# A change to a kernel

A Trainium2 kernel in raw Bass. Each change is traced through the code before it is run; then its result is given, and at the end why.

## The inputs

From the reference program:

~~~python
D_MODEL = 1024
BATCH = 1
SEQ = 256
DEPTH = 2
N_HEADS_ATTN = 8
HEAD_DIM = 64
N_KV_GROUPS = 2
HEADS_PER_GROUP = N_HEADS_ATTN // N_KV_GROUPS
D_ATTN = N_HEADS_ATTN * HEAD_DIM
D_KV = N_KV_GROUPS * HEAD_DIM
D_CONV = D_MODEL - D_ATTN
CONV_WIDTH = 3
CMP_BLOCK = 32
CMP_STRIDE = 16
CMP_OVERLAP = CMP_BLOCK // CMP_STRIDE
CMP_HIDDEN = 256
SEL_BLOCK = 64
SEL_RATIO = SEL_BLOCK // CMP_STRIDE
N_SELECT = 16
WINDOW = 512
Q_BLOCK = 128
ROPE_THETA = 500000.0
ROPE_DIM = HEAD_DIM // 4
D_FF = 2816
N_GATES = 3 * N_HEADS_ATTN
D_IN_PROJ = D_ATTN + 6 * D_KV + N_GATES + 3 * D_CONV
EPS = 1e-6
NEG_INF = -1e30
FORCE_SCORE = 1e9
MAX_POS_OFFSET = 1024
SCALE = 1.0 / math.sqrt(HEAD_DIM)
DEPTH_2 = 1
GRID_W = 64
CTX_LEN = 256
N_MOD = 6
F_GROUPS = 8
F_GROUP_DIM = 128
F_WIDTH = F_GROUPS * F_GROUP_DIM
D_INNER = 2 * D_MODEL
N_HEADS = D_INNER // HEAD_DIM
N_GROUPS = 4
HEADS_PER_GROUP_2 = N_HEADS // N_GROUPS
D_STATE = 128
BC_WIDTH = N_GROUPS * D_STATE
CONV_K = 5
CHUNK = 128
def setup_inputs(seed=0):
    out = dict(first_inputs(seed))
    for name, value in second_inputs(seed + 1).items():
        if name != "x":
            out[name + "_2"] = value
    return out
def setup_inputs(seed=0):
    import zlib
    import numpy as np
    out = dict(_drawn_inputs(seed))
    spreads = {}
    factors = {'cmp_pe_k': 8.0,
     'cmp_pe_v': 3.398,
     'ctx_2': 8.0,
     'c_ctx_2': 6.061,
     'b_mod_2': 3.707,
     'norm1_w_2': 7.136,
     'norm2_w_2': 3.548,
     'conv_b_2': 8.0,
     'd_skip_2': 64.0,
     'ssd_norm_w_2': 8.0,
     'b_router_2': 8.0,
     'b_gate_up_2': 8.0,
     'b_down_2': 42.027}
    for name, (base, spread) in spreads.items():
        noise = np.random.default_rng([zlib.crc32(name.encode()), seed]).standard_normal(out[name].shape)
        drawn = base * np.exp(spread * noise) if base else spread * noise
        out[name] = __import__('jax').numpy.asarray(drawn.astype(out[name].dtype))
    for name, factor in factors.items():
        out[name] = (out[name] * factor).astype(out[name].dtype)
    return out
~~~

## The kernel

This version passes the check below. Parts that the changes do not touch are left out, as marked.

~~~python
import numpy as np
import concourse.bass as bass
from concourse import mybir
F32 = mybir.dt.float32
F32R = mybir.dt.float32r
I32 = mybir.dt.int32
U32 = mybir.dt.uint32
ALU = mybir.AluOpType
ACT = mybir.ActivationFunctionType
AX = mybir.AxisListType
P = 128
SEQ = 256
MT = SEQ // P
D = 1024
KD = D // P
# ... lines 16 to 148 left out
    at, off = {}, 0
    for k, v in c.items():
        at[k] = (off, v.shape[1])
        off += v.shape[1]
    return at, np.concatenate([v.astype(np.float32) for v in c.values()], axis=1)
# ... lines 154 to 175 left out
        self.before, self.turn = before, before.turn + 1 if before else 1
class Kernel:
# ... lines 178 to 183 left out
        self.bank = [nc.alloc_psum_tensor(f"bank{i}", [P, 512], F32) for i in range(8)]
# ... lines 185 to 204 left out
        at = self.nc.sbuf_base
# ... lines 206 to 263 left out
        sp, at, up = self.nc.sync, self.s.at, self.s.up
# ... lines 265 to 278 left out
        act, at, up = self.nc.scalar, self.s.at, self.s.up
# ... lines 280 to 290 left out
        dve, at, up = self.nc.vector, self.s.at, self.s.up
# ... lines 292 to 315 left out
        pe, at, up = self.nc.tensor, self.s.at, self.s.up
# ... lines 317 to 332 left out
        pe, at, up = self.nc.tensor, self.s.at, self.s.up
# ... lines 334 to 355 left out
        act, at, up = self.nc.scalar, self.s.at, self.s.up
# ... lines 357 to 362 left out
        pool, at, up = self.nc.gpsimd, self.s.at, self.s.up
# ... lines 364 to 369 left out
        pool, at, up = self.nc.gpsimd, self.s.at, self.s.up
# ... lines 371 to 376 left out
        act, at, up = self.nc.scalar, self.s.at, self.s.up
# ... lines 378 to 381 left out
        dve, at, up = self.nc.vector, self.s.at, self.s.up
# ... lines 383 to 386 left out
        pe, at, up = self.nc.tensor, self.s.at, self.s.up
# ... lines 388 to 399 left out
        act, at, up = self.nc.scalar, self.s.at, self.s.up
# ... lines 401 to 412 left out
        dve, at, up = self.nc.vector, self.s.at, self.s.up
# ... lines 414 to 429 left out
        pe, at, up = self.nc.tensor, self.s.at, self.s.up
# ... lines 431 to 438 left out
        act, at, up = self.nc.scalar, self.s.at, self.s.up
# ... lines 440 to 450 left out
        dve, at, up = self.nc.vector, self.s.at, self.s.up
# ... lines 452 to 463 left out
        act, at, up = self.nc.scalar, self.s.at, self.s.up
# ... lines 465 to 472 left out
        pool, at, up = self.nc.gpsimd, self.s.at, self.s.up
# ... lines 474 to 480 left out
        dve, at, up = self.nc.vector, self.s.at, self.s.up
# ... lines 482 to 504 left out
        at = self.layer * N_LAYER_COLS + LAYER_COLS[name][0]
# ... lines 506 to 515 left out
        pe, at, up = self.nc.tensor, self.s.at, self.s.up
# ... lines 517 to 546 left out
        act, at, up = self.nc.scalar, self.s.at, self.s.up
# ... lines 548 to 588 left out
        dve, at, up = self.nc.vector, self.s.at, self.s.up
# ... lines 590 to 627 left out
    def ffn(self, st, before, pre, post_row, last_ffn=False):
        self.ffn_views()
        self.st, self.last_ffn = st, last_ffn
        self.before, self.gain = before, self.gain_of(pre)
# ... lines 632 to 637 left out
        act, at, up = self.nc.scalar, self.s.at, self.s.up
# ... lines 639 to 650 left out
        dve, at, up, last = self.nc.vector, self.s.at, self.s.up, self.s.last
# ... lines 652 to 694 left out
        at = [0]
# ... lines 696 to 718 left out
        at[0] = scratch
# ... lines 720 to 729 left out
        pool, at, up = self.nc.gpsimd, self.s.at, self.s.up
# ... lines 731 to 757 left out
        pe, at, up, bank = self.nc.tensor, self.s.at, self.s.up, self.bank
# ... lines 759 to 775 left out
        pe, at, up, bank = self.nc.tensor, self.s.at, self.s.up, self.bank
# ... lines 777 to 789 left out
        pe, at, up = self.nc.tensor, self.s.at, self.s.up
# ... lines 791 to 802 left out
        pe, at, up = self.nc.tensor, self.s.at, self.s.up
# ... lines 804 to 821 left out
        pe, at, up, bank, ident = self.nc.tensor, self.s.at, self.s.up, self.bank, self.ident
# ... lines 823 to 887 left out
        pe, at = self.nc.tensor, self.s.at
# ... lines 889 to 892 left out
        pe, at = self.nc.tensor, self.s.at
# ... lines 894 to 898 left out
        pe, at, up = self.nc.tensor, self.s.at, self.s.up
# ... lines 900 to 922 left out
        pe, at, up, bank = self.nc.tensor, self.s.at, self.s.up, self.bank
# ... lines 924 to 934 left out
        pe, at, up = self.nc.tensor, self.s.at, self.s.up
# ... lines 936 to 942 left out
        pe, at, up, bank = self.nc.tensor, self.s.at, self.s.up, self.bank
# ... lines 944 to 953 left out
        pe, at, up, bank = self.nc.tensor, self.s.at, self.s.up, self.bank
# ... lines 955 to 963 left out
        pe, at, up = self.nc.tensor, self.s.at, self.s.up
# ... lines 965 to 971 left out
        pe, at, up = self.nc.tensor, self.s.at, self.s.up
# ... lines 973 to 977 left out
        pe, at, up, bank = self.nc.tensor, self.s.at, self.s.up, self.bank
# ... lines 979 to 994 left out
        pe, at, up, bank = self.nc.tensor, self.s.at, self.s.up, self.bank
# ... lines 996 to 1008 left out
        dve, at, up = self.nc.vector, self.s.at, self.s.up
# ... lines 1010 to 1014 left out
        dve, at, up = self.nc.vector, self.s.at, self.s.up
# ... lines 1016 to 1022 left out
        act, at, up = self.nc.scalar, self.s.at, self.s.up
# ... lines 1024 to 1040 left out
        act, at = self.nc.scalar, self.s.at
# ... lines 1042 to 1047 left out
        act, at, up = self.nc.scalar, self.s.at, self.s.up
# ... lines 1049 to 1053 left out
        act, at, up, bank = self.nc.scalar, self.s.at, self.s.up, self.bank
# ... lines 1055 to 1124 left out
        act, at, up = self.nc.scalar, self.s.at, self.s.up
# ... lines 1126 to 1134 left out
        dve, at, up = self.nc.vector, self.s.at, self.s.up
# ... lines 1136 to 1144 left out
        dve, at, up = self.nc.vector, self.s.at, self.s.up
# ... lines 1146 to 1154 left out
        dve, at, up, last = self.nc.vector, self.s.at, self.s.up, self.s.last
# ... lines 1156 to 1173 left out
        dve, at, up = self.nc.vector, self.s.at, self.s.up
# ... lines 1175 to 1182 left out
        dve, at, up, last, bank = self.nc.vector, self.s.at, self.s.up, self.s.last, self.bank
# ... lines 1184 to 1278 left out
        dve, at, up = self.nc.vector, self.s.at, self.s.up
# ... lines 1280 to 1285 left out
        dve, at, up = self.nc.vector, self.s.at, self.s.up
# ... lines 1287 to 1291 left out
        dve, at, up, last, att = self.nc.vector, self.s.at, self.s.up, self.s.last, self.att
# ... lines 1293 to 1307 left out
        dve, at, up, last, att = self.nc.vector, self.s.at, self.s.up, self.s.last, self.att
# ... lines 1309 to 1322 left out
        dve.tensor_tensor(s3, s3, coef.unsqueeze(2).broadcast_to([P, 16, NCP]), ALU.mult).then_inc(*up("cmp_p", st))
    def pool_conv(self, st):
        pool, at, up, last = self.nc.gpsimd, self.s.at, self.s.up, self.s.last
        pool.wait_ge(*at("dma_cw", st))
        pool.wait_ge(*at("dma_shift", st, 2, 1))
        for n, un in ((2, self.u), (1, self.u1), (0, self.u2)):
            for m in range(MT):
                pool.tensor_tensor(un[:, m, :], un[:, m, :], self.cw[:, n, :], ALU.mult).then_inc(*up("conv_tap"))
        for m in range(MT):
            for other in (self.u1, self.u2):
                pool.wait_ge(*last("conv_tap"))
                pool.tensor_tensor(self.u[:, m, :], self.u[:, m, :], other[:, m, :], ALU.add).then_inc(
                    *(up("conv_tap", st) if m and other is self.u2 else up("conv_tap")))
    def dve_conv_gate(self, st):
        dve, at, up = self.nc.vector, self.s.at, self.s.up
        dve.wait_ge(*at("conv_tap", st))
        dve.wait_ge(*at("z", st, 5, 1))
        dve.tensor_tensor(self.u, self.u, self.bg, ALU.mult).then_inc(*up("conv", st))
    def mixer(self, st, before, post_row, conv_row):
        self.mixer_views()
        self.before = before
        self.z_done, self.xc_done, self.bg_done = [None] * 4, [None] * 2, [None] * 2
        self.mod_at = 6 * self.layer
        self.pool_mixer(st, before, post_row, conv_row)
        self.pe_mixer(st)
        self.act_mixer(st)
        self.dve_mixer(st)
    def second_views(self):
        def w(off, *dims):
            return view(self.work, off, *dims)
        def wr(off, *dims):
            return view(self.work_r, off, *dims)
        cat2, arr2 = packed(constants_2())
        n2 = arr2.shape[1]
        self.consts2, self.cols2 = w(1024, n2), w(1024 + n2, N_COLS_2)
        self.con = {k: self.consts2[:, a:a + n] for k, (a, n) in cat2.items()}
        self.col2 = {k: self.cols2[:, a:a + n] for k, (a, n) in COLS_2.items()}
        at = 1024 + n2 + N_COLS_2
        self.gain1, self.gain2 = w(at, 2, KD), w(at + 2 * KD, KD)
        self.ident_r, self.neg_r = wr(at + 3 * KD, P), [wr(at + 3 * KD + (1 + d) * P, P) for d in range(2)]
        self.base = 3072
        assert at + 3 * KD + 3 * P <= self.base
        self.g1, self.g2 = self.row, self.cols
        self.ctx = w(20480, MT, D)
        self.src = [w(14336, KD, SEQ), w(16384, KD, SEQ)]
        self.hx = [wr(14336, KD, SEQ), wr(16384, KD, SEQ)]
        self.h_st = [w(3072 + d * D_INNER, D_INNER) for d in range(2)]
        self.X = w(7168, MT, D_INNER)
        self.xw_c = [[w(7168 + (2 * d + t) * 512, 512) for t in range(MT)] for d in range(2)]
        self.x1s = w(9216, MT, D)
        self.acc = [w(11264 + i * SEQ, SEQ) for i in range(3)]
        self.T = [{k: w(12032 + 128 * i, MT, 2, NH2) for i, k in enumerate(("dt", "dA", "acs", "dX"))},
                  {k: w(12544 + 128 * i, MT, 2, NH2)
                   for i, k in enumerate(("dt", "dA", "acs", "dX", "d_in", "d_all", "nb"))}]
        self.a_neg, self.tmp2 = w(13440, 2 * NH2), w(13504, 128)
        self.xw = w(13632, 512)
        self.Xc = [w(18432 + i * D, MT, 512) for i in range(2)]
        self.Bc = [w(20480 + d * D, MT, BC) for d in range(2)]
        self.y = w(18432, MT, D_INNER)
        self.yo, self.cbT = w(22528, 512), [w(23040 + i * P, P) for i in range(2)]
        self.dec = [w(11264 + i * 512, 4, P) for i in range(2)]
        self.B = w(0, 2, BC)
        self.BT = [view(self.xf, d * 2048, NG2, SEQ) for d in range(2)]
        self.CT = [view(self.xf, d * 2048 + 1024, NG2, SEQ) for d in range(2)]
        self.z = self.ring[2][:, :].rearrange("p (m n) -> p m n", m=MT)
        self.U = [self.row, self.cols]
        self.conv_w = self.col2["conv_w"].rearrange("p (b i) -> p b i", i=6)
        four = w(11264, 4 * SEQ + 2 * P)
        self.four = four
        self.cs_t = four[:, 0:4 * SEQ].rearrange("p (m n) -> p m n", m=MT)
        self.c_d, self.s_d = four[:, 4 * SEQ:4 * SEQ + P], four[:, 4 * SEQ + P:4 * SEQ + 2 * P]
        self.gates2 = [self.xf[:, j * 2048:(j + 1) * 2048].rearrange("p (m n) -> p m n", m=MT) for j in range(2)]
        self.AB = w(7168, 8, 2 * SEQ)
        self.uT = [wr(3072 + j * 2048, KD, SEQ) for j in range(2)]
        self.yT = [wr(7168, 2 * KD, SEQ), wr(14336, 2 * KD, SEQ)]
        self.mix = w(18432, MT, D)
        self.mixT = self.uT
        self.ob = w(14336, MT, D)
        self.blocks = [("Bc", d, j, 16 + 4 * d + j) for d in range(2) for j in range(4)]
        self.blocks += [("Xc", g, j, 4 * g + j) for g in range(NG2) for j in range(4)]
# ... lines 1403 to 1408 stand in the diff
            n = 1 if u % 2 else 2
            self.pieces.append(range(p, p + n))
            p += n
        assert p == 24
    def pool_context(self):
        pool, up, t = self.nc.gpsimd, self.s.up, self.t
        pool.dma_start(self.consts2, t["consts2"]).then_inc(*up("dma_second"))
        pool.dma_start(self.cols2, t["cols2"]).then_inc(*up("dma_second", 0))
        pool.dma_start(self.ctx, t["ctx"].rearrange("(m p) d -> p m d", p=P)).then_inc(*up("dma_ctx", 0))
        self.pool_rstd("ctx", 2)
    def act_context_norm(self):
        act, at, up = self.nc.scalar, self.s.at, self.s.up
        act.wait_ge(*at("dma_ctx", 0))
        act.wait_ge(*self.s.last("sum_sq"))
        self.act_rstd("ctx", self.ctx, D, 2)
        act.wait_ge(*at("dma_second", 0))
        for src, dst in ((self.ident, self.ident_r), (self.con["neg_f"], self.neg_r[0]), (self.con["neg_b"], self.neg_r[1])):
            i = act.copy(dst, src)
        i.then_inc(*up("masks", 0))
    def dve_gains(self):
        dve, at, up = self.nc.vector, self.s.at, self.s.up
        dve.wait_ge(*at("dma_second", 0))
        dve.wait_ge(*at("mod_added", 11))
        for i in range(2):
            dve.scalar_tensor_tensor(self.gain1[:, i], self.mod_T[:, 1, :, i], 1.0, self.col2["norm1"], ALU.add,
                                     ALU.mult).then_inc(*up("mod_T"))
        dve.scalar_tensor_tensor(self.gain2, self.mod_T[:, 4, :, 0], 1.0, self.col2["norm2"], ALU.add,
                                 ALU.mult).then_inc(*up("mod_T", 0))
    def pe_turn_whole(self, st, src, waits):
        pe, at, up = self.nc.tensor, self.s.at, self.s.up
        for w in waits:
            pe.wait_ge(*at(*w))
        for q in range(KD // 2):
            for k in (0, 1):
                for m in range(MT):
                    tr = pe.transpose(self.bank[4 + q][:, k * SEQ + m * P:k * SEQ + (m + 1) * P],
                                      src[:, m, (2 * q + k) * P:(2 * q + k + 1) * P], self.ident)
            tr.then_inc(*up("turned", st, q))
    def act_turn_even(self, st, gain, shift, dst):
        act, at, up = self.nc.scalar, self.s.at, self.s.up
        for q in (0, 2):
            act.wait_ge(*at("turned", st, q))
            for j in (0, 1):
                k = 2 * q + j
                act.activation(dst[:, k, :], self.bank[4 + q][:, j * SEQ:(j + 1) * SEQ], ACT.Identity,
                               scale=gain[:, k:k + 1], bias=shift[:, k:k + 1]).then_inc(*up("turn_even", st, k))
    def dve_turn_odd(self, st, gain, shift, dst):
        dve, at, up = self.nc.vector, self.s.at, self.s.up
        dve.wait_ge(*at("mod_T", 0))
        for q in (1, 3):
            dve.wait_ge(*at("turned", st, q))
            for j in (0, 1):
                k = 2 * q + j
                dve.tensor_scalar(dst[:, k, :], self.bank[4 + q][:, j * SEQ:(j + 1) * SEQ], gain[:, k:k + 1],
                                  shift[:, k:k + 1], ALU.mult, ALU.add).then_inc(*up("turn_odd", st, k))
    def pe_context_turned(self):
        self.pe_turn_whole("ctx", self.ctx, [("scaled0", "ctx"), ("scaled1", "ctx"), ("hT_lo", self.st, 9),
                                             ("hT_lo", self.st, 10)])
    def act_context_turned(self):
        self.nc.scalar.wait_ge(*self.s.at("mod_T", 0))
        self.act_turn_even("ctx", self.gain1[:, 1], self.mod_T[:, 0, :, 1], self.src[0])
    def dve_context_turned(self):
        self.dve_turn_odd("ctx", self.gain1[:, 1], self.mod_T[:, 0, :, 1], self.src[0])
    def conv_src(self, n):
        return self.src[0] if n < 24 else self.src[1]
    def conv_turns(self, n):
        return self.blocks[n][0] != "C"
    def conv_at(self, n):
        return self.freed_at(self.conv_chunk[n]) if self.blocks[n][2] == 3 else self.s.at("conv_mm", n)
    def pe_conv(self, n):
        pe, at, up, bank = self.nc.tensor, self.s.at, self.s.up, self.bank
        kind, a, j, block = self.blocks[n]
        if j == 0:
            self.conv_now = self.pe_take_raw()
        ch, w = self.conv_now
        self.conv_chunk[n] = ch.c
        pe.wait_ge(*(at("tap", n - 2) if n >= 2 else at("hout", self.before, 0, n)))
        for k in range(KD):
            mm = pe.matmul(bank[n % 2][:, 0:SEQ], w[:, k, j * P:(j + 1) * P], self.conv_src(n)[:, k, :],
                           start=(k == 0), stop=(k == KD - 1))
# ... lines 1489 to 1492 left out
        pe, at, up = self.nc.tensor, self.s.at, self.s.up
        kind, a, j, block = self.blocks[n]
        pe.wait_ge(*at("conv_silu", n))
        before = [i for i in range(n) if i % 2 == n % 2 and self.conv_turns(i)]
# ... lines 1497 to 1502 left out
        act, at, up = self.nc.scalar, self.s.at, self.s.up
# ... lines 1504 to 1510 left out
        act, at, up = self.nc.scalar, self.s.at, self.s.up
# ... lines 1512 to 1524 left out
        dve, at, up, last = self.nc.vector, self.s.at, self.s.up, self.s.last
# ... lines 1526 to 1548 left out
        pe, at, up, bank = self.nc.tensor, self.s.at, self.s.up, self.bank
# ... lines 1550 to 1557 left out
        act, at, up, last = self.nc.scalar, self.s.at, self.s.up, self.s.last
# ... lines 1559 to 1568 left out
        act, at, up = self.nc.scalar, self.s.at, self.s.up
# ... lines 1570 to 1583 left out
        dve, at, up, last = self.nc.vector, self.s.at, self.s.up, self.s.last
# ... lines 1585 to 1594 left out
        dve, at, up, last = self.nc.vector, self.s.at, self.s.up, self.s.last
# ... lines 1596 to 1609 left out
        dve, at, up = self.nc.vector, self.s.at, self.s.up
# ... lines 1611 to 1620 left out
        pe, at, up = self.nc.tensor, self.s.at, self.s.up
# ... lines 1622 to 1633 left out
        act, at, up = self.nc.scalar, self.s.at, self.s.up
# ... lines 1635 to 1638 left out
        dve, at, up = self.nc.vector, self.s.at, self.s.up
# ... lines 1640 to 1743 left out
    def pe_unit(self, u):
# ... lines 1745 to 1755 left out
        for half in range(2):
            if u:
                pe.wait_ge(*at("dec_exp", u - 1, half))
            pe.matmul(bank[2 + half][:, :].rearrange("p (h l) -> p h l", h=4), self.ident_r, spread(self.neg_r[d], 1, 4),
# ... lines 1760 to 2068 left out
        pool.dma_start(self.four, self.t["fourier"]).then_inc(*up("dma_four", 0))
        for m in range(MT):
            sq, r = self.stat[:, 20 + 2 * m:22 + 2 * m], self.stat[:, 24 + m:25 + m]
            pool.wait_ge(*at("sum_sq", "y", m, 1))
            pool.tensor_scalar(r, sq[:, 0:1], sq[:, 1:2], EPS, ALU.add, ALU.add).then_inc(*up("mean_sq", "y", m))
            pool.wait_ge(*at("mean_sq", "y", m))
            pool.tensor_tensor(r, r, self.stat[:, 62:63], ALU.pow).then_inc(*up("rstd", "y", m))
    def pe_second(self):
        self.pe_projections()
        for u in range(16):
            self.pe_unit(u)
        self.pe_dense()
    def act_second(self):
        self.act_projections()
        self.act_split(1)
        for u in range(16):
            self.act_unit(u)
        self.act_dense()
    def dve_second(self):
        self.dve_projections()
        self.dve_split(1)
        for u in range(16):
            self.dve_unit(u)
        self.dve_dense()
    def pool_second(self):
        self.pool_projections()
        self.pool_dense()
    def second(self, before):
        self.before = before
        self.conv_chunk, self.dt_chunk, self.piece_done = {}, {}, {}
        self.gate_done2 = {}
        self.first_piece = self.act_half
        self.pool_second()
        self.pe_second()
        self.act_second()
        self.dve_second()
    def moe_views(self):
        at = [self.base]
        slot5 = WORK - CHUNK - 256
        def take(*dims):
            v = view(self.work, at[0], *dims)
            at[0] += int(np.prod(dims))
            assert at[0] <= slot5, at[0]
            return v
        self.slots = [*(r[:, :] for r in self.ring), self.split_f[:, 0:CHUNK], self.split_f[:, CHUNK:2 * CHUNK],
                      self.work[:, slot5:slot5 + CHUNK]]
        self.h2T = view(self.xf, 0, KD, SEQ)
        ew = ROUNDS * N_EXP + 1
        self.xs, self.squares, self.gate, self.silu = take(MT, D), take(D), take(512), take(512)
        self.bias, self.b_down = take(2 * D), take(D)
        self.xg, self.a, self.aT, self.yb = take(KD, SLOTS), take(512), take(4, 2, SLOTS), take(512)
        self.Pm, self.PW, self.PT, self.sel = take(MT, SLOTS), take(MT, 2 * SLOTS), take(MT * P), take(SLOTS)
        self.rank, self.weight = take(MT, ew), take(MT, ew)
        assert at[0] <= 13632
        at[0] = 14336
        self.end, self.WT, self.W4, self.by_group = take(MT, D), take(MT * P), take(MT, TOP_K, N_EXP), take(SEQ)
        self.M, self.W, self.eq = take(MT, N_EXP), take(MT, N_EXP), take(MT, TOP_K, N_EXP)
        self.top, self.idx_f, self.ew = take(MT, 8), take(MT, 8), take(MT, 8)
        self.sums, self.over, self.logits = take(8), take(4), take(MT, N_EXP)
        self.idx_u = take(MT, 8).bitcast(U32)
    def pool_router(self):
        pool, at, up, t = self.nc.gpsimd, self.s.at, self.s.up, self.t
        pool.wait_ge(*at("mix_turned", 1, 1))
        pool.dma_start(self.b_down[0:N_EXP, :], t["b_down"]).then_inc(*up("dma_b_down", 0))
        pool.dma_start(self.bias[0:N_EXP, :], t["b_gate_up"]).then_inc(*up("dma_bias", 0))
        pool.memset(self.yb, 0.0).then_inc(*up("zeros"))
        pool.memset(self.PT, 0.0).then_inc(*up("zeros"))
        pool.memset(self.rank, -1000.0).then_inc(*up("zeros"))
        pool.memset(self.weight, 0.0).then_inc(*up("zeros", 0))
        for m in range(MT):
            self.pool_rstd_of("h2", 0, m)
    def pe_shift(self):
        pe, at, up = self.nc.tensor, self.s.at, self.s.up
        w_r = self.col2["w_router"].rearrange("p (k n) -> p k n", k=KD)
        pe.wait_ge(*at("mix_lo", 0, 0))
        for k in range(KD):
            mm = pe.matmul(self.bank[4][:, 0:N_EXP], self.mod_T[:, 3, k, 0:1].broadcast_to([P, P]), w_r[:, k, :],
                           start=(k == 0), stop=(k == KD - 1))
        mm.then_inc(*up("shift_mm", 0))
    def dve_shift(self):
# ... lines 2149 to 2154 stand in the diff
        for m in range(MT):
            for h in range(2):
                pe.wait_ge(*at("x_new", "second", m, h))
                for k in range(4):
# ... lines 2159 to 2164 stand in the diff
            pe.wait_ge(*at("turn_odd", "h2", h))
        for kk in range(2):
            for j in range(4):
                mm = pe.matmul(bank[0][32 * j:32 * j + 32, 0:SEQ], w_r[:, 2 * j + kk, :], self.h2T[:, 2 * j + kk, :],
                               start=(kk == 0), stop=(kk == 1))
        mm.then_inc(*up("logits_T", 0))
        pe.wait_ge(*at("route", "by_group"))
        for m in range(MT):
# ... lines 2173 to 2178 stand in the diff
        pe.matmul(bank[2][:, 32:64], con["ones"], M[:, 0, :], start=False, stop=True).then_inc(*up("counts", 0))
        pe.matmul(bank[3][:, 0:64], con["ones"], flat(M), start=True, stop=True).then_inc(*up("counts", 1))
    def pe_b_down(self):
        pe, at, up, bank = self.nc.tensor, self.s.at, self.s.up, self.bank
        pe.wait_ge(*at("route", "W"))
        for m in range(MT):
            tr = pe.transpose(bank[2][0:N_EXP, m * P:(m + 1) * P], self.W[:, m, :], self.ident)
        tr.then_inc(*up("W_turned", 0))
        pe.wait_ge(*at("dma_b_down", 0))
        pe.wait_ge(*at("WT", 0))
        for m in range(MT):
            for h in range(2):
                mm = pe.matmul(bank[4 + 2 * m + h][:, :], self.WT[0:N_EXP, m * P:(m + 1) * P],
                               self.b_down[0:N_EXP, h * 512:(h + 1) * 512], start=True, stop=False)
        pe.wait_ge(*at("dma_bias", 0))
        pe.wait_ge(*at("zeros", 0))
    def act_router(self):
        act, at, up, last, bank = self.nc.scalar, self.s.at, self.s.up, self.s.last, self.bank
        for h in range(2):
            act.wait_ge(*at("turned", "h2", 0, h))
            for k in range(4):
                i = act.activation(self.h2T[:, 4 * h + k, 0:P], bank[4 + h][:, k * P:(k + 1) * P], ACT.Identity,
                                   scale=self.gain2[:, 4 * h + k:4 * h + k + 1])
            i.then_inc(*up("turn_even", "h2", h))
        for m in range(MT):
            act.wait_ge(*at("x_new", "second", m, 1))
            if m:
                act.wait_ge(*at("sum_sq", "h2", 0))
            act.activation(self.squares, self.x[:, m, :], ACT.Square, scale=D ** -0.5,
                           accum_out=self.stat[:, m:m + 1]).then_inc(*up("sum_sq", "h2", m))
        for m in range(MT):
            act.wait_ge(*at("rstd", "h2", m))
            act.activation(self.xs[:, m, :], self.x[:, m, :], ACT.Identity,
                           scale=self.stat[:, m:m + 1]).then_inc(*up("scaled", "h2", m))
        act.wait_ge(*at("route", "top"))
        for m in range(MT):
            act.activation(self.ew[:, m, 0:TOP_K], self.top[:, m, 0:TOP_K], ACT.Exp, bias=self.sums[:, m:m + 1],
                           accum_out=self.sums[:, 2 + m:3 + m]).then_inc(*up("top_exp", m))
    def act_b_down(self):
        act, at, up = self.nc.scalar, self.s.at, self.s.up
        act.wait_ge(*at("W_turned", 0))
        act.copy(self.WT[0:N_EXP, :], self.bank[2][0:N_EXP, 0:MT * P]).then_inc(*up("WT", 0))
    def dve_router(self):
        dve, at, up, last, bank = self.nc.vector, self.s.at, self.s.up, self.s.last, self.bank
        top, idx_f, idx_u, ew, sums, eq = self.top, self.idx_f, self.idx_u, self.ew, self.sums, self.eq
        M, W, rank, weight, logits = self.M, self.W, self.rank, self.weight, self.logits
        for h in range(2):
            dve.wait_ge(*at("turned", "h2", 1, h))
            for k in range(4):
                i = dve.tensor_scalar(self.h2T[:, 4 * h + k, P:2 * P], bank[6 + h][:, k * P:(k + 1) * P],
                                      self.gain2[:, 4 * h + k:4 * h + k + 1], None, ALU.mult)
            i.then_inc(*up("turn_odd", "h2", h))
        dve.wait_ge(*at("logits_T", 0))
        dve.tensor_copy(self.by_group, bank[0][:, 0:SEQ]).then_inc(*up("route", "by_group"))
        dve.wait_ge(*at("logits", 0))
        for m in range(MT):
            dve.wait_ge(*at("rstd", "h2", m))
            dve.scalar_tensor_tensor(logits[:, m, :], bank[1][:, m * N_EXP:(m + 1) * N_EXP], self.stat[:, m:m + 1],
                                     self.shifted, ALU.mult, ALU.add).then_inc(*up("route", "logits", m))
        for m in range(MT):
            dve.wait_ge(*at("route", "logits", m))
            dve.max(top[:, m, :], logits[:, m, :]).then_inc(*up("route", "max", m))
        for m in range(MT):
            dve.wait_ge(*at("route", "max", m))
            dve.max_index(idx_u[:, m, :], top[:, m, :], logits[:, m, :]).then_inc(*up("route"))
        dve.tensor_scalar(sums[:, 0:2], top[:, :, 0], -1.0, None, ALU.mult).then_inc(*up("route", "top"))
        dve.wait_ge(*last("route"))
        dve.tensor_copy(idx_f, idx_u).then_inc(*up("route"))
        dve.wait_ge(*last("route"))
        experts = self.con["slot"][:, 0:N_EXP].unsqueeze(1).unsqueeze(1).broadcast_to([P, MT, TOP_K, N_EXP])
        dve.tensor_tensor(eq, experts, spread(idx_f[:, :, 0:TOP_K], 3, N_EXP), ALU.is_equal).then_inc(*up("route"))
        dve.wait_ge(*last("route"))
        dve.tensor_reduce(M, eq.rearrange("p m k n -> p m n k"), AX.X, ALU.add).then_inc(*up("route", "M"))
        dve.wait_ge(*at("top_exp", MT - 1))
        dve.reciprocal(sums[:, 4:6], sums[:, 2:4]).then_inc(*up("route"))
        dve.wait_ge(*at("counts", 0))
        dve.wait_ge(*at("route", "M"))
        dve.wait_ge(*at("zeros", 0))
        dve.scalar_tensor_tensor(rank[:, :, 0:N_EXP], bank[2][:, 0:64].rearrange("p (m n) -> p m n", m=MT), 1.0, M, ALU.add,
                                 ALU.mult).then_inc(*up("route"))
# ... lines 2259 to 2643 left out
def build_program(make, tensors):
    known = {}
    for _ in range(2):
# ... lines 2647 to 2664 left out
~~~

## The check

Each version is built for the chip and then run in the instruction-level simulator with its race detector on. The run must end, and the outputs must be finite and agree with the reference within bounds. A version can fail by a data race, a semaphore race, a deadlock, NaN or inf, wrong values, a read of memory that it has not written, or a refusal by the build. The simulator fills memory that was never written with NaN and refuses most reads of bytes that still belong to an earlier tile.

## Change 1, to the kernel above

~~~diff
--- before.py
+++ after.py
@@ -1403,6 +1403,7 @@
         self.blocks += [(k, d, j, b + 4 * d + j) for d in range(2) for k, b in (("B", 16), ("C", 24)) for j in range(4)]
         self.blocks += [("X", g, j, 4 * g + j) for g in range(NG2) for j in range(4)]
         self.shifted = w(13632, N_EXP)
+        self.w_of_none = wr(at + 3 * KD + P, SEQ)
         self.units = [(d, m, g) for g in range(NG2) for d, m in ((0, 0), (1, 1), (0, 1), (1, 0))]
         self.pieces, p = [], 0
         for u in range(16):
@@ -2149,6 +2150,9 @@
         dve, at, up = self.nc.vector, self.s.at, self.s.up
         dve.wait_ge(*at("shift_mm", 0))
         dve.tensor_tensor(self.shifted, self.bank[4][:, 0:N_EXP], self.col2["b_router"], ALU.add).then_inc(*up("shifted", 0))
+    def pe_keep(self, n):
+        for _ in range(n):
+            self.nc.tensor.matmul(self.bank[3][:, 0:SEQ], self.ident_r, self.w_of_none, start=True, stop=True)
     def pe_router(self):
         pe, at, up, bank = self.nc.tensor, self.s.at, self.s.up, self.bank
         pe.wait_ge(*at("shifted", 0))
@@ -2159,6 +2163,7 @@
                     tr = pe.transpose(bank[4 + 2 * m + h][:, k * P:(k + 1) * P],
                                       self.x[:, m, (4 * h + k) * P:(4 * h + k + 1) * P], self.ident)
                 tr.then_inc(*up("turned", "h2", m, h))
+            self.pe_keep(12 if m else 6)
         w_r = self.col2["w_router"].rearrange("p (k n) -> p k n", k=KD)
         for h in range(2):
             pe.wait_ge(*at("turn_even", "h2", h))
@@ -2173,6 +2178,7 @@
             mm = pe.matmul(bank[1][:, m * N_EXP:(m + 1) * N_EXP], self.by_group[:, m * P:(m + 1) * P],
                            self.con["row_of"][:, 0:N_EXP], start=True, stop=True)
         mm.then_inc(*up("logits", 0))
+        self.pe_keep(18)
         pe.wait_ge(*at("route", "M"))
         con, M = self.con, self.M
         pe.matmul(bank[2][:, 0:64], con["before"], flat(M), start=True, stop=False)
~~~

### Trace

1. Hunk 1 adds a view, `self.w_of_none = wr(at + 3 * KD + P, SEQ)`, 256 columns of `work_r`. Hunk 2 adds `pe_keep(n)`: n matmuls of `ident_r` by that view into `bank[3][:, 0:SEQ]`, with no wait and no increment. Hunk 3 calls it with 6 after the m=0 transposes and 12 after the m=1 transposes. Hunk 4 calls it with 18 between `logits` and `at("route", "M")`.

2. Which bytes does the view cover? In `second_views`, `at = 1024 + n2 + N_COLS_2`. `ident_r` lies at `at+24` for 128 words. `neg_r[0]` starts at `at+152` and `neg_r[1]` at `at+280`, 128 words each. `w_of_none` runs from `at+152` to `at+408`, exactly the two masks. The assertion `at + 3 * KD + 3 * P <= self.base` keeps this below 3072. `at` is not reassigned among the printed lines before the new one.

3. Are those bytes written and still alive? `act_context_norm` copies `ident`, `neg_f` and `neg_b` into the three tiles and increments `masks` after the last. `pe_unit` uses `ident_r` and `neg_r[d]` as operands well before the router. `moe_views` takes its tiles from `self.base` = 3072 upward, and the router still reads `con` and `col2` just below. No printed writer reaches the masks, so this is written data.

4. Operand legality: the stationary operand is 128x128 and the moving one 128x256, both float32r views. The output is 256 fp32, or 1 KiB, inside one 2 KiB bank. `pe_unit` already pairs `ident_r` with `neg_r`. The junk product is an identity times a mask, and no one consumes it, provided that bank 3 is rewritten before its next read.

5. Next use of bank 3: `pe.matmul(bank[3][:, 0:64], con["ones"], flat(M), start=True, stop=True)`. It follows all keeps on the PE queue. The Trainium skill's PSUM page states that matmuls complete in program order and that `first_mm` overwrites its elements. The 64 columns are fresh. Columns 64 to 255 keep junk, which the printed reads do not touch.

6. Do the 18 keeps of hunk 4 collide with a reader? At that point PE has passed `route by_group`, which DVE reaches after `logits_T`; that in turn follows `turn_odd` and x_new(1,1). `dve_router` reads banks 6, 7, 0, 1 and then 2 before `counts`; `act_router` reads 4 and 5. Bank 3 has no printed reader there. Accumulation groups in banks 1 and 2 are in other banks, so their written bits are safe.

7. The same question for the 12 keeps at m=1: x_new(0,0), (0,1), (1,0) and (1,1) have all been awaited. Any readers that produce the new x from PSUM are finished.

8. The 6 keeps at m=0 have passed only x_new(0,0) and x_new(0,1). Could bank 3 still hold m=1 data? The producer, `pe_dense` with its evacuation, is left out. Printed evidence: `pe_shift` writes `bank[4]` after only `mix_lo(0,0)`, without x_new(0,0), and `pe_router` waits for `shifted` before reusing bank 4. That suggests bank 4 was freed by the mix turn and does not hold a projection result.

9. If the final projection is elsewhere, its four [128,512] fp32 results take one bank each. Placed in banks 0 to 3, either `2*m+h` or `2*h+m` gives bank 3 to (1,1). Its evacuation is signalled by x_new(1,1), which the first six keeps precede. PE would then write bank 3 while another engine reads it, or before the read. The PSUM page calls such a same-bank pairing a collision that hardware does not arbitrate. An alternation over two banks, or an earlier evacuation into `ob`, would remove this; the printed lines do not say.

10. Could waiting create a cycle? The added matmuls wait for nothing, and the semaphore increments around them are unchanged: `turned` and `logits` are signalled before the keeps. Deadlock and semaphore races close.

11. Forecast: operands, lifetime, later bank-3 use and the second and third keep groups hold. The riskiest access is the first group's write of bank 3, issued before x_new(1,1); no printed wait orders it after an m=1 evacuation. The bank allocation suggested by `pe_shift` makes a PSUM race the likeliest failure, with a pass possible if the hidden evacuation finishes earlier.

Verdict before the run: it fails with a data race (chance of passing: 46 in 100).

### Result

The version failed with a data race.

~~~text
PsumBankConflict: PSUM bank conflict (core 0): DVE READ(bank3) and the earlier PE WRITE(bank3) both use PSUM bank 3, partitions 0-31, and nothing orders them: the earlier instruction is PE instruction #6820 and engine DVE is only synchronized with PE instructions through #6806.
Prior Instruction I-12673 :  PE Matmult out=[dt.float32@bank3_set:[[512, 128], [1, 256]]] in=[dt.float32r@work_r_51_set+2777:[[23456, 128], [1, 256]], dt.float32r@work_r_51_set+2649:[[23456, 128], [1, 128]]] start_tensor_calc=True stop_tensor_calc=True tile_size=(128, 128) tile_position=(0, 0) 
Current Instruction I-12637 : DVE TensorTensor out=[dt.float32@work_set+15872:[[23456, 128], [1, 512]]] in=[dt.float32@bank3_set:[[512, 128], [1, 512]], dt.float32@row_set+512:[[1024, 128], [1, 512]]] op=AluOpType.mult  update:S[second_dve]++1
~~~

## Trying a fix

Step 9 found it: a first-group keep writes bank 3 before x_new(1,1). PE #6820 is that write; DVE I-12637 reads bank3 into work+15872, which is `ob` m=1, h=1. DVE is synchronized with PE only through #6806, so nothing orders the pair.

~~~diff
--- before.py
+++ after.py
@@ -2153,5 +2153,5 @@
     def pe_keep(self, n):
         for _ in range(n):
-            self.nc.tensor.matmul(self.bank[3][:, 0:SEQ], self.ident_r, self.w_of_none, start=True, stop=True)
+            self.nc.tensor.matmul(self.bank[0][:, 0:SEQ], self.ident_r, self.w_of_none, start=True, stop=True)
     def pe_router(self):
         pe, at, up, bank = self.nc.tensor, self.s.at, self.s.up, self.bank
~~~

Bank 0 likely holds the (0,0) projection, whose reader ends before x_new(0,0), awaited ahead of the first keeps. The second group precedes the `logits_T` matmuls, which start afresh in all four quadrants. The last group follows the wait for `by_group`, the printed read of bank 0. No count or space changes. The risk is a left-out layout that gives bank 0 to another half, or a later reader; both seem unlikely. Chance of passing: 90 in 100.

The patched version passed the check.

The pass confirms that the first group no longer meets an unordered reader; it was not run on a chip. Bank 0's earlier contents were a guess at left-out lines. The patch cures the fault, adds no wait and keeps every keep. It also moves the 12 and 18 keeps, which needed no move: both follow `x_new` of (1,1). The 18 also follow `at("route", "by_group")`, after the copy out of bank 0.

## Why change 1 failed

A PSUM bank and quadrant may be written again only after a wait that covers its last reader on another engine; here that is `x_new` of m=1, awaited in the second trip over m. Before the change, `pe_router` wrote bank 3 first at `counts`, after every `x_new`.

A chip could give wrong results too (not run): the PSUM skill page says a TensorE write and a VectorE access to one bank and quadrant at once raise an error and can return wrong data. A keep that lands earlier overwrites the result's first 256 columns.

The trace in hindsight. The forecast was right. Steps 8 and 9 decided it: six keeps after only the m=0 waits, and bank 3 carrying (1,1). The bank map rested on the left-out `pe_dense`, argued from `pe_shift` and marked as open; the message settles it for bank 3, so that evacuation was neither early nor in another bank.

Step 6 is false in "then 2 before `counts`": `dve_router` waits `at("counts", 0)` and then reads `bank[2]`. The step's finding that bank 3 has no printed reader there is unaffected.

To carry over. When filler matmuls are put into a PSUM bank inside a loop over m, list the waits passed at the first trip and check that they cover the evacuation of whatever that bank still holds for later trips.
